# A change to a kernel

A Trainium2 kernel in raw Bass. Each change is traced through the code before it is run; then its result is given, and at the end why.

## The inputs

From the reference program:

~~~python
D_MODEL = 1024
BATCH = 1
SEQ = 256
DEPTH = 2
N_HEADS = 16
HEAD_DIM = D_MODEL // N_HEADS
N_KV_HEADS = 4
GROUP = N_HEADS // N_KV_HEADS
ROT_DIM = HEAD_DIM // 4
ROPE_THETA = 500000.0
WINDOW = 128
BLOCK = 128
CONV_WIDTH = D_MODEL
CONV_K = 3
D_FF = -(-8 * D_MODEL // (3 * 256)) * 256
Q_W = N_HEADS * HEAD_DIM
KV_W = N_KV_HEADS * HEAD_DIM
IN_COLS = Q_W + 2 * KV_W + 3 * CONV_WIDTH + 2 * D_MODEL
RMS_EPS = 1e-6
NEG_INF = -1e30
CHUNK = 64
N_A_LAYERS = DEPTH // 2
N_B_LAYERS = DEPTH - N_A_LAYERS
EPS = 1e-6
MA_HEADS = 8
MA_QK = 64
MA_V = D_MODEL // MA_HEADS
MA_CONV = 4
MA_QK_COLS = 2 * MA_HEADS * MA_QK
MA_PROJ = MA_QK_COLS + 2 * D_MODEL + 2 * MA_HEADS
SB_HEADS = 16
SB_DIM = D_MODEL // SB_HEADS
SB_BLOCK = 128
PEER_HEADS = 8
PEER_NKEYS = 128
PEER_EXPERTS = PEER_NKEYS * PEER_NKEYS
PEER_QDIM = 256
PEER_TOPK = 16
PEER_BLOCK = 128
_drawn_inputs = setup_inputs
def setup_inputs(seed=0):
    out = dict(first_inputs(seed))
    for name, value in second_inputs(seed + 1).items():
        if name != "x":
            out[name + "_2"] = value
    return out
def setup_inputs(seed=0):
    import zlib
    import numpy as np
    out = dict(_drawn_inputs(seed))
    spreads = {}
    factors = {'attn_sink': 8.0,
     'ada_b_2': 8.0,
     'norm_mix_g_2': 8.0,
     'norm_ffn_g_2': 8.0,
     'ma_hnorm_g_2': 8.0,
     'kv_ada_b_2': 8.0,
     'kv_norm_g_2': 8.0,
     'k_norm_g_2': 8.0,
     'sb_q_norm_g_2': 8.0}
    for name, (base, spread) in spreads.items():
        noise = np.random.default_rng([zlib.crc32(name.encode()), seed]).standard_normal(out[name].shape)
        drawn = base * np.exp(spread * noise) if base else spread * noise
        out[name] = __import__('jax').numpy.asarray(drawn.astype(out[name].dtype))
    for name, factor in factors.items():
        out[name] = (out[name] * factor).astype(out[name].dtype)
    return out
~~~

## The kernel

This version passes the check below. Parts that the changes do not touch are left out, as marked.

~~~python
import math
from contextlib import ExitStack
import numpy as np
import concourse.bass as bass
from concourse import mybir
F32 = mybir.dt.float32
F32R = mybir.dt.float32r
I32 = mybir.dt.int32
U32 = mybir.dt.uint32
ALU = mybir.AluOpType
ACT = mybir.ActivationFunctionType
AX = mybir.AxisListType
P = 128
D = 1024
SEQ = 256
NT = SEQ // P
KC = D // P
DEPTH = 2
# ... lines 19 to 25 left out
FC = D_FF // P
EPS = 1e-6
NEG = -1e30
R, B = 3, 4
# ... lines 30 to 40 left out
D_UNITS = 4 + 4 + 4 + 4 + 4 + FC - NT
# ... lines 42 to 55 left out
PEER_HEADS, NKEYS, TOPK = 8, 128, 16
# ... lines 57 to 59 left out
ADA_CHUNKS = 2 * 6 * KC + 2 * KC
ADA_LAYER = ADA_CHUNKS // DEPTH
KV_ADA = 2 * 6 * KC
# ... lines 63 to 75 stand in the diff
        out.append(r)
    return out
ROW = places_in_turn()
LAST_LENT = max(q for q in range(LENT) if ROW[q] in IN_WEIGHTS)
EARLIER = [[p for p in range(q) if ROW[p] == ROW[q]][-1:] for q in range(len(ROW))]
TURN = [ROW[:q + 1].count(ROW[q]) for q in range(len(ROW))]
PART = 2
LAST = DEPTH * NT * PICKS - 1
# ... lines 84 to 90 left out
FIRST_OF_SIDE = [tt * PICKS + SIDE[tt * PICKS:(tt + 1) * PICKS].index(s) for tt in range(DEPTH * NT) for s in range(2)]
LAST_OF_SIDE = [(tt + 1) * PICKS - 1 - SIDE[tt * PICKS:(tt + 1) * PICKS][::-1].index(s) for tt in range(DEPTH * NT) for s in range(2)]
# ... lines 93 to 95 left out
def counted(first, steps):
    out = []
    for name, n in steps:
# ... lines 99 to 105 stand in the diff
def choice(name, n, calls=1, quiet=0):
    whole, done, out = calls * sum(CHOICE_WORK) - quiet, -quiet, []
    for i, w in enumerate(calls * CHOICE_WORK):
        out.append(((name, i), n * max(0, done + w) // whole - n * max(0, done) // whole))
        done += w
    return out
def groups_of(t):
    return [(("core", i), CORE) for i in range(len(STICK_GROUPS[t]) + 2)]
def plan_of(t):
    out, q, step = ((3, 3, 48), (2, 2, 23))[t]
# ... lines 116 to 123 stand in the diff
N_MIX, N_FFN, N_KV, LCONV = 0, 2 * KC, 4 * KC, 5 * KC
NCOL2 = 5 * KC + LSTM_CONV * KC
PEER_A_UNITS = 8 + 8 + 8 + 2
# ... lines 127 to 129 left out
SLOTS_L, SLOTS_B, R2, SLOTS_T = 8, 12, 2, 12
# ... lines 131 to 133 left out
STICK_EARLIER = [[m for m in range(n) if STICK_BY[m] == STICK_BY[n]][-1:] for n in range(len(STICK_BY))]
LAST_IN_ROWS = max(n for n in range(len(STICK_BY)) if STICK_BY[n] == 2)
LATE_COLUMNS, LATE_ROWS_BACK = {2: (2, 4, 6, 8), 3: (10, 12, 14, 16)}, 20
# ... lines 137 to 143 stand in the diff
STICK_FULL = [DEPTH * A_UNITS + LSTM_A_UNITS + PEER_A_UNITS + TILE_A_UNITS * t + 11 for t in range(NT)]
def build(nc, ins, out):
    ctx = ExitStack()
    with ctx:
        def sem(name):
            return ctx.enter_context(nc.semaphore(name))
        def psum(name):
            return ctx.enter_context(nc.psum_tensor(name, [P, 512], F32))
        def sb(name, shape, dt=F32, stack=ctx):
            return stack.enter_context(nc.sbuf_tensor(name, shape, dt))
        def twice(name, shape, stack=ctx):
# ... lines 155 to 160 left out
        normed = ExitStack()
# ... lines 162 to 164 left out
        hT, hT_r = twice("hT", [P, KC, SEQ])
        wring, wring_r = twice("wring", [P, B, KC, COLS])
        adac = sb("adac", [P, ADA_CHUNKS])
# ... lines 168 to 171 left out
        modA = sb("modA", [P, 5, KC])
# ... lines 173 to 181 left out
        def sa(name, shape, dt=F32):
# ... lines 183 to 191 left out
        def st(name, shape, dt=F32):
# ... lines 193 to 203 left out
        S = st("S", [P, 2, NT, KEYS_AND_SINK])
# ... lines 205 to 235 left out
        def sl(name, shape, dt=F32):
# ... lines 237 to 258 left out
        def se(name, shape, dt=F32):
# ... lines 260 to 262 left out
        hrow = se("hrow", [P, NT, 2, D])
# ... lines 264 to 274 left out
        hilof = se("hilof", [P, 2, PICKS])
        se("w2_rest", [P, KC // 2 * COLS - 12 * P])
        ef = hilof
        eidx = se("eidx", [P, NT, PICKS], I32)
        wsum = se("wsum", [P, PEER_HEADS])
        wexp = se("wexp", [P, NT, PEER_HEADS, TOPK])
        dots = se("dots", [P, PICKS])
        gel = se("gel", [P, PICKS])
        ring_a = wring[:, R2:B].rearrange("p r k n -> p (r k n)").rearrange("p (r d) -> p r d", d=2 * D)
        ring_b = se("ring_b", [P, HALF_RING, 2 * D])
        diag = junk[:, :].rearrange("p (r n) -> p r n", n=HALF_TILE)
# ... lines 286 to 291 stand in the diff
        qp1 = sb("qp1", [P, 2 * PEER_HEADS, P], F32, early)
        early.close()
        qp = (sc1, qp1)
        def stick_weights(n):
# ... lines 296 to 298 left out
            if b == 2:
                rows = ring_c[:, :, :].rearrange("p r n -> p (r n)").rearrange("p (k n) -> p k n", n=COLS)
                return lambda k: rows[:, k, :]
            high = hrow[:, 1].rearrange("p s d -> p (s d)").rearrange("p (k n) -> p k n", n=COLS)
            return lambda k: high[:, k, :] if k < KC // 2 else w2_low[:, k - KC // 2, :]
        qpt = cand[:, :, :].rearrange("p h (a n) -> p (h a) n", a=2)
        def sk(name, shape, dt=F32):
            return sb(name, shape, dt)
        after = sk("after", [P, P])
        tri = sk("tri", [P, P])
        ones = sk("ones", [P, P])
        qkg = sk("qkg", [P, 2, SB_DIM])
# ... lines 311 to 317 stand in the diff
        az, sp_ = pair_in(cand, 0), pair_in(cand, 1)
        ls, ex = pair_in(sc, 0), pair_in(sc, 1)
        hkT = ex[:, :, :].rearrange("p a n -> p (a n)").rearrange("p (k n) -> p k n", n=P)
        krow, qrow = [v[:, :, :].rearrange("p a n -> p (a n)") for v in (sp_, ls)]
        def sqT(t):
            return hT[:, :, (1 - t) * P:(2 - t) * P]
        pd = [psum("pd0"), psum("pd1")]
        pa = [psum("pa0"), psum("pa1")]
        pr = [psum(f"pr{i}") for i in range(4)]
        psc, ppt, po = pr[0:2], pr[2], pr[3]
        w_in_slot = [sem(f"w_in_slot{i}") for i in range(B)]
# ... lines 329 to 333 left out
        pd_full, pd_free = sem("pd_full"), sem("pd_free")
        pa_full, pa_free = sem("pa_full"), sem("pa_free")
# ... lines 336 to 352 left out
        late_rows = sem("late_rows")
# ... lines 354 to 375 left out
        yT_ready = sem("yT_ready")
# ... lines 377 to 380 left out
        qp_ready, sc_ready, chosen = sem("qp_ready"), sem("sc_ready"), sem("chosen")
        g_arg, g_exp = sem("g_arg"), sem("g_exp")
# ... lines 383 to 388 stand in the diff
        dots_ready, halves_ready = sem("dots_ready"), sem("halves_ready")
        diag_ready, sums_full, sums_read = sem("diag_ready"), sem("sums_full"), sem("sums_read")
# ... lines 391 to 415 left out
        def place_of(j):
            return R if j == SLOTS_B - 2 else 1 if j == SLOTS_B - 1 else j % R
        def place(j):
            return wring[:, place_of(j)]
        @block.sync
        def _(sp):
# ... lines 422 to 425 left out
            def load(l, i):
# ... lines 427 to 434 left out
                sp.dma_start(slot(i)[:, 0:n, :].rearrange("p k n -> p (k n)"), src.rearrange("a p n -> p (a n)")).then_inc(w_in_slot[i % R], 16)
# ... lines 436 to 458 left out
            for j in range(SLOTS_B):
                if j == R:
                    small_lstm()
                if j == SLOTS_B - 3:
                    sp.wait_ge(mixed, 1)
# ... lines 464 to 466 left out
                sp.dma_start(place(j).rearrange("p k n -> p (k n)"), ins["w_lstm"][j]).then_inc(w_in_slot[place_of(j)], 16)
            sp.wait_ge(w_free, S2 + SLOTS_B + R)
            for m in range(NT * SLOTS_T):
# ... lines 470 to 484 left out
                elif b == 2:
                    if not STICK_EARLIER[m]:
                        sp.wait_ge(rows_free, LAST_LENT + 1)
                    sp.dma_start(ring_c[:, :, :].rearrange("p r n -> p (r n)"), which).then_inc(w2_in[b], 16)
                else:
                    if not STICK_EARLIER[m]:
                        sp.wait_ge(dots_ready, NT * PICKS // PART)
                    sp.dma_start(hrow[:, 1].rearrange("p s d -> p (s d)"), which[:, 0:2 * D]).then_inc(w2_in[b], 16)
                    sp.dma_start(w2_low[:, :, :].rearrange("p k n -> p (k n)"), which[:, 2 * D:4 * D]).then_inc(w2_in[b], 16)
# ... lines 494 to 506 left out
        def landed_b(j):
            r = place_of(j)
            return 16 if r == R else DEPTH * LANDED_LAYER[r] + 16 * (j // R + 1)
        @block.tensor
        def _(pe):
# ... lines 512 to 515 left out
            def mm(out_, lhsT, rhs, start, stop):
                m = nc.tensor.matmul(out_, lhsT, rhs, start=start, stop=stop)
                if not stop and owed[0]:
                    m.then_inc(w_free, 1)
                    owed[0] -= 1
                elif not stop and owed_half[0]:
                    m.then_inc(half_used, 1)
                    owed_half[0] -= 1
                return m
            def settle():
                for count, freed in ((owed, w_free), (owed_half, half_used)):
                    if count[0]:
                        pe.drain().then_inc(freed, count[0])
                        count[0] = 0
# ... lines 530 to 568 left out
            nd, na = [0], [0]
# ... lines 570 to 577 left out
            def bank_d():
                u = nd[0]
                nd[0] += 1
                pe.wait_ge(pd_free, u + 1)
                return pd[u % 2]
            def bank_a():
                u = na[0]
                na[0] += 1
                pe.wait_ge(pa_free, u + 1)
                return pa[u % 2]
# ... lines 588 to 594 left out
            for l in range(DEPTH):
# ... lines 596 to 644 left out
                for j in range(KC // 2):
                    if j == 2:
                        pe.wait_ge(pd_free, nd[0] + 2)
# ... lines 648 to 652 left out
                    m.then_inc(pa_full, 1)
                for j in range(KV_HEADS // 2):
# ... lines 655 to 658 left out
                    m.then_inc(pa_full, 1)
# ... lines 660 to 784 left out
                def first_columns():
# ... lines 786 to 790 left out
                    m.then_inc(pa_full, 1)
# ... lines 792 to 804 left out
                for i in range(FFN_S + 1, DOWN_S):
# ... lines 806 to 808 left out
                    for n in (2 * i, 2 * i + 1):
                        split(n)
                        for c in range(2):
# ... lines 812 to 814 left out
                            if n % 2:
                                m.then_inc(pd_full, 1)
# ... lines 817 to 828 left out
            def gate_row_half(c0, half):
# ... lines 830 to 834 left out
                m.then_inc(pa_full, 1)
# ... lines 836 to 838 left out
            def experts_first():
                def columns_of_tile(t):
                    pe.wait_ge(txn_ready, t + 1)
                    tile_columns(bank_d, pd_full, xn[:, t])
                def queries(t, j, after_column=lambda c: None):
                    m = SLOTS_L + j
                    if t == 0:
                        pe.wait_ge(w_in_slot[place_of(m)], landed_b(m))
                    b = bank_a()
                    for c in range(4):
                        for k in range(KC):
                            i = mm(b[:, c * P:(c + 1) * P], place(m)[:, k, c * P:(c + 1) * P], hT[:, k, t * P:(t + 1) * P],
                                   k == 0, k == KC - 1)
                        if c == 3:
                            i.then_inc(pa_full, 1)
# ... lines 854 to 867 stand in the diff
                            i.then_inc(late_rows, 1)
                    elif m % 2:
                        i.then_inc(pd_full, 1)
                def divided_queries(t, j):
                    queries(t, j, lambda c: weighted(0, EARLY_COLUMNS[t, j][c], False))
                b = bank_d()
                out_rows(b, 0, 12)
                out_rows(b, 0, 13)
                b = bank_d()
                out_rows(b, 0, 14)
                y_columns(1)
                out_rows(b, 0, 15)
# ... lines 880 to 907 stand in the diff
                for k, (_, c) in zip(EARLY_GATES, LATE_ROWS):
                    weighted(0, k, False)
                    gate_row(c * KC)
            def rows_back(t):
                for s in range(2):
                    cut = slice(t * P + s * HALF_TILE, t * P + (s + 1) * HALF_TILE)
                    for half in range(2):
                        b = bank_a()
                        for i in range(4):
                            for a in range(2):
                                m = nc.tensor.matmul(b[a * HALF_TILE:(a + 1) * HALF_TILE, i * P:(i + 1) * P], hT[:, 4 * half + i, cut], ident[:, :],
                                                     start=True, stop=True)
                        m.then_inc(pa_full, 1)
            def key_bank(q, q4):
# ... lines 922 to 928 left out
                m.then_inc(pa_full, 1)
            idle_products(WARM["lstm input"])
            for t in range(NT):
                for j in range(2):
# ... lines 933 to 943 left out
                    i.then_inc(pa_full, 1)
            for m in range(4, 8):
# ... lines 946 to 949 left out
                i.then_inc(pd_full, 1)
# ... lines 951 to 959 left out
            def gate_piece(p, part=None):
# ... lines 961 to 966 left out
                ks = range(KC // 2) if part is None else range(part * (KC // 4), (part + 1) * (KC // 4))
# ... lines 968 to 970 left out
                if m % 2:
                    i.then_inc(pd_full, 1)
# ... lines 973 to 987 left out
            def lstm_scores(h):
# ... lines 989 to 997 left out
                nc.tensor.matmul(pr[2 + h % 2][:, SEQ:3 * P], k_[:, P:SEQ], q_[:, P:SEQ], start=True, stop=True).then_inc(st_full, 1)
            def lstm_values(h):
# ... lines 1000 to 1004 left out
                nc.tensor.matmul(b[:, n:2 * n], Pl[:, h % 2, 2 * P:3 * P], vaug[:, 1, h, :], start=False, stop=True).then_inc(pa_full, 1)
# ... lines 1006 to 1018 left out
            def y_columns(t):
                for half in range(2):
# ... lines 1021 to 1025 left out
                    m.then_inc(pa_full, 1)
# ... lines 1027 to 1029 left out
            def weighted(tt, k, late=True):
                until = tt * PICKS + (multiplied(k) if late else k)
                while multiplied_rows[0] < until:
                    q = multiplied_rows[0]
                    both = q + 1 < min(until, PAIRED) and SIDE[q] != SIDE[q + 1]
                    multiplied_rows[0] += 2 if both else 1
                    if q % PICKS == 0 and tt:
                        pe.wait_ge(sums_read, tt)
                    pe.wait_ge(diag_ready, multiplied_rows[0])
                    for half in range(2):
                        for p in range(q, multiplied_rows[0]):
                            side = slice(SIDE[p] * HALF_TILE, (SIDE[p] + 1) * HALF_TILE)
                            m = nc.tensor.matmul(pr[half][side, :], diag[:, p % DIAGS, :], row(p)[:, D + half * 512:D + (half + 1) * 512],
                                                 start=p in FIRST_OF_SIDE, stop=p in LAST_OF_SIDE)
                            if half:
                                m.then_inc(rows_free, 1)
                            elif p == LAST:
                                m.then_inc(sums_full, 1)
                if k == PICKS:
                    pe.drain().then_inc(sums_full, 1)
# ... lines 1050 to 1062 left out
            def second_layer(t):
# ... lines 1064 to 1069 left out
                pe.wait_ge(thT_ready, NT + 2 * t + 1)
# ... lines 1071 to 1081 left out
                groups, g0, ks = STICK_GROUPS[t], STICK_BEFORE[t], t + 1
# ... lines 1083 to 1105 left out
                def stick_values(g):
# ... lines 1107 to 1116 left out
                    m.then_inc(pa_full if g in (len(groups) // 2 - 1, len(groups) - 1) else a_used, 1)
# ... lines 1118 to 1138 left out
                pe.wait_ge(thT_ready, NT + 2 * t + 2)
                def late_queries(j, after_column=lambda c: None):
# ... lines 1141 to 1143 left out
                    for c in range(4):
# ... lines 1145 to 1147 left out
                        if c == 3:
                            i.then_inc(pa_full, 1)
# ... lines 1150 to 1171 left out
        def _(act):
            act.sem_inc(pa_free, 2)
            act.sem_inc(pt_ready, 1)
            def squares(e, t):
# ... lines 1176 to 1178 left out
                nc.scalar.activation(rsx[:, t:t + 1], ssx[:, t:t + 1], ACT.Abs_reciprocal_sqrt, bias=EPS, scale=1.0 / D).then_inc(ss_ready, 1)
# ... lines 1180 to 1186 left out
            def take():
                u = na[0]
                na[0] += 1
                act.wait_ge(pa_full, u + 1)
                return pa[u % 2][:, :]
            def upper(l, n):
                act.wait_ge(half_used, l * HALVES + n + 1)
                i = n // 2
                if n % 2 == 0:
                    act.wait_ge(w_in_slot[i % R], landed_b(i) if l == DEPTH else l * LANDED_LAYER[i % R] + landed(i))
                cast_half(l, n)
            def tile_upper(l, n, t):
                for j in range(2):
                    c, cut = slice(4 * j, 4 * j + 4), slice(t * P, (t + 1) * P)
                    act.wait_ge(h_raw, 8 * l + 4 * n + 2 * t + j + 1)
                    nc.scalar.copy(hhi[:, c, cut] if n else x_hi[:, t, c, :], hT[:, c, cut]).then_inc(h_hi, 1)
            def tile_modulated(t):
                u = DEPTH * D_UNITS + 2 * t + 1
                act.wait_ge(pd_full, u + 1)
                for i in range(4):
                    c = 4 + i
                    nc.scalar.activation(hT[:, c, t * P:(t + 1) * P], pd[u % 2][:, i * P:(i + 1) * P], ACT.Identity,
                                         scale=modA[:, 0, c:c + 1], bias=adac[:, c:c + 1])
                act.drain().then_inc(hT_upper, 1)
                for j in range(2):
                    c, cut = slice(4 * j, 4 * j + 4), slice(t * P, (t + 1) * P)
                    if j == 0:
                        act.wait_ge(h_raw, 8 * DEPTH + t + 1)
                    nc.scalar.copy(x_hi[:, t, c, :], hT[:, c, cut]).then_inc(h_hi, 1)
            def v_rows(j, t):
                nc.scalar.copy(vaug[:, t, 4 * j:4 * j + 4, 0:LSTM_V], take().rearrange("p (h v) -> p h v", v=LSTM_V)).then_inc(pa_free, 1)
# ... lines 1218 to 1226 left out
            for l in range(DEPTH):
                def row_square(n, k):
# ... lines 1229 to 1235 left out
                    else:
                        nc.scalar.activation(rsm[:, t:t + 1], ssm[:, t, 1:2], ACT.Abs_reciprocal_sqrt, bias=ms[:, t:t + 1],
                                             scale=1.0 / D).then_inc(ssm_ready, 1)
                    act.drain()
                assert LEAD == 3
                for k, (t, c) in enumerate(((0, 0), (0, 1), (1, 0), (1, 1), (0, 2), (1, 2))):
                    if k >= 2:
                        upper(l, k + 2)
                    nc.scalar.copy(zrow[:, t, c * 512:(c + 1) * 512], take()).then_inc(pa_free, 1)
# ... lines 1245 to 1247 left out
                for j in range(4):
                    nc.scalar.copy(cbT[:, 2 * j:2 * j + 2, :].rearrange("p c n -> p (c n)"), take()).then_inc(pa_free, 1)
                    upper(l, 2 * CB_S + j + LEAD)
                for j in range(4):
                    nc.scalar.copy(qT[:, 2 * j:2 * j + 2, :].rearrange("p c n -> p (c n)"), take()).then_inc(pa_free, 1)
                for j in range(2):
                    nc.scalar.copy(kT[:, 2 * j:2 * j + 2, :].rearrange("p c n -> p (c n)"), take()).then_inc(pa_free, 1)
# ... lines 1255 to 1263 left out
                for s in range(16):
# ... lines 1265 to 1268 left out
                    if dst is not None:
                        if s // 4 == 2:
                            act.wait_ge(cc_free, l * 4 + j + 1)
                        nc.scalar.copy(dst[:, 2 * j:2 * j + 2, :].rearrange("p c n -> p (c n)"), take()).then_inc(pa_free, 1)
# ... lines 1273 to 1306 left out
                for u in range(FC):
# ... lines 1308 to 1311 left out
                    else:
                        act.wait_ge(pd_full, l * D_UNITS + D_UNITS - FC + u + 1)
                    act.wait_ge(silu_free, l * FC + u + 1)
                    nc.scalar.activation(silu[:, u % 2, :], (pr[u] if u < NT else pd[u % 2])[:, 0:SEQ], ACT.Silu).then_inc(silu_ready, 1)
                    if u % 2:
                        upper(l, FFN_H + u + LEAD)
                    if u == 3:
                        nc.scalar.copy(fhi[:, 0:2, :].rearrange("p c n -> p (c n)"), take()).then_inc(first_split, 1)
# ... lines 1320 to 1340 left out
                else:
# ... lines 1342 to 1344 left out
                    tile_modulated(1)
                    upper(l + 1, 3)
# ... lines 1347 to 1389 stand in the diff
                for k, (g, _) in zip(EARLY_GATES, LATE_ROWS):
                    gelus(0, k)
                    gate_rows(g)
            def gate_row_half(g, half):
                nc.scalar.copy(grows[:, g, half * 512:(half + 1) * 512], take()).then_inc(pa_free, 1)
# ... lines 1395 to 1397 left out
            def tile_squares(t, done, seeded=False):
                act.wait_ge(done, t + 1)
                nc.scalar.activation(xn[:, t, :], x[:, t, :], ACT.Square, accum_out=ssx[:, t:t + 1])
                if seeded:
                    act.drain()
                    nc.scalar.activation(rsx[:, t:t + 1], ssx[:, t:t + 1], ACT.Abs_reciprocal_sqrt, bias=EPS, scale=1.0 / D)
                act.drain().then_inc(tss_ready, 1)
            def rows_back(t):
                for s in range(2):
                    for half in range(2):
                        nc.scalar.copy(hrow[:, t, s, half * 512:(half + 1) * 512], take()).then_inc(pa_free, 1)
            def exponents(n, t, h0, h1):
                act.wait_ge(g_arg, n + 1)
                nc.scalar.activation(wexp[:, t, h0:h1], wexp[:, t, h0:h1], ACT.Exp).then_inc(g_exp, 1)
            gated = [0]
            def last_gelu(q):
                i, c = q % PICKS, CHOSEN[q // PICKS][q % PICKS]
# ... lines 1415 to 1417 left out
                nc.scalar.activation(gel[:, i:i + 1], gel[:, i:i + 1], ACT.Copy, scale=wexp[:, q // PICKS % NT, c // TOPK, c % TOPK:c % TOPK + 1])
                act.drain()
                act.wait_ge(rows_free, q - DIAGS + 1)
                nc.scalar.activation(diag[:, q % DIAGS, :], halves[:, :], ACT.Copy, scale=gel[:, i:i + 1]).then_inc(diag_ready, 1)
            def gelus(tt, k):
                while gated[0] < (tt * PICKS + k) // PART:
                    g = gated[0]
                    gated[0] += 1
                    p = g * PART % PICKS
                    if g * PART == PAIRED:
                        for q in range(PAIRED, LAST + 1):
                            last_gelu(q)
                        continue
                    act.wait_ge(dots_ready, g + 1)
                    nc.scalar.activation(gel[:, p:p + PART], dots[:, p:p + PART], ACT.Gelu)
                    act.drain()
                    for i in range(p, p + PART):
                        c = CHOSEN[g * PART // PICKS][i]
                        nc.scalar.activation(gel[:, i:i + 1], gel[:, i:i + 1], ACT.Copy,
                                             scale=wexp[:, g * PART // PICKS % NT, c // TOPK, c % TOPK:c % TOPK + 1])
                    act.drain()
                    for q in range(g * PART, (g + 1) * PART):
                        if q >= DIAGS:
                            act.wait_ge(rows_free, q - DIAGS + 1)
                        nc.scalar.activation(diag[:, q % DIAGS, :], halves[:, :], ACT.Copy, scale=gel[:, q % PICKS:q % PICKS + 1]).then_inc(diag_ready, 1)
# ... lines 1443 to 1463 left out
            nc.scalar.activation(gl[:, :], ge[:, :], ACT.Ln, bias=1.0).then_inc(if_log, 1)
            silu_columns(3)
            act.wait_ge(if_sum, 1)
            nc.scalar.activation(gm[:, :], gm[:, :], ACT.Exp, scale=-1.0).then_inc(if_exp, 1)
            upper(DEPTH, 12)
            upper(DEPTH, 13)
            def gate_tangents(w):
                u, t = 8 + w // 4 * NT + w % NT, w % NT
                act.wait_ge(pd_full, DEPTH * D_UNITS + u + 1)
                nc.scalar.activation(so[:, t, w // 4 * 512:(w // 4 + 1) * 512], pd[(DEPTH * D_UNITS + u) % 2][:, :], ACT.Tanh,
                                     scale=0.5).then_inc(pd_free, 1)
# ... lines 1475 to 1477 left out
            for h in range(LSTM_HEADS + 1):
                if h < LSTM_HEADS:
                    act.wait_ge(d_pre, h + 1)
                    nc.scalar.activation(Dt[:, h % 2, :], Dt[:, h % 2, :], ACT.Exp, scale=-1.0).then_inc(d_ready, 1)
# ... lines 1482 to 1511 left out
            act.wait_ge(yT_ready, 2 * NT)
# ... lines 1513 to 1518 left out
            def second_layer(t):
# ... lines 1520 to 1523 left out
                for n, dst in enumerate((krow[:, :], vrow[:, t], qrow[:, :])):
                    for j in range(2):
                        nc.scalar.copy(dst[:, j * 512:(j + 1) * 512], take()).then_inc(pa_free, 1)
# ... lines 1527 to 1529 left out
                for dst in (skT[:, :, cut], sqT(t)):
                    for half in range(2):
                        nc.scalar.copy(dst[:, 4 * half:4 * half + 4, :], take().rearrange("p (c n) -> p c n", n=P)).then_inc(pa_free, 1)
# ... lines 1533 to 1535 left out
                def logs(i):
# ... lines 1537 to 1543 left out
                    nc.scalar.activation(az[:, r, :], az[:, r, :], ACT.Ln, bias=1.0).then_inc(sL_ready, 1)
# ... lines 1545 to 1556 left out
                for half in range(2):
                    nc.scalar.copy(xn[:, t, half * 512:(half + 1) * 512], take()).then_inc(pa_free, 1)
                act.drain().then_inc(ty_rows, 1)
                gelus(tt, at["o"])
                for half in range(2):
                    nc.scalar.copy(hT[:, 4 * half:4 * half + 4, cut], take().rearrange("p (c n) -> p c n", n=P)).then_inc(pa_free, 1)
# ... lines 1563 to 1566 left out
                def late_query(j):
                    nc.scalar.copy(flat(qpt[:, 4 * j:4 * j + 4, :]), take()).then_inc(pa_free, 1)
                    act.drain().then_inc(qp_ready, 1)
                def late_key(j):
                    nc.scalar.copy(flat(sc[:, 4 * j:4 * j + 4, :]), take()).then_inc(pa_free, 1)
# ... lines 1572 to 1594 left out
            gelus(3, PICKS)
        @block.gpsimd
        def _(pool):
            pool.wait_ge(w_in_slot[0], 16)
# ... lines 1599 to 1602 left out
            with pool.Fori(0, ADA_CHUNKS // 2) as i:
                for a in range(2):
# ... lines 1605 to 1610 stand in the diff
                    for r in range(2):
                        if q == ROW.index(HALF_RING + 2 * r):
                            pool.wait_ge(w_free, S2 + SLOTS_B - 3 + r + R)
                    if q == RETURNED:
# ... lines 1615 to 1624 left out
        def _(dve):
            dve.sem_inc(pd_free, 2)
# ... lines 1627 to 1680 left out
            nd = [0]
            def take():
                u = nd[0]
                nd[0] += 1
                dve.wait_ge(pd_full, u + 1)
                return pd[u % 2]
# ... lines 1687 to 1689 left out
            def tile_raw(l, n, t):
                cut = slice(t * P, (t + 1) * P)
                for j in range(2):
# ... lines 1693 to 1695 left out
                    nc.vector.tensor_tensor(hT[:, c, cut], b[:, :].rearrange("p (c n) -> p c n", c=4), gb, ALU.mult).then_inc(pd_free, 1)
# ... lines 1697 to 1705 left out
            def shift(n):
                c = KV_ADA if n == 4 else ((n // 2) * 6 + 3 * (n % 2)) * KC
                return adac[:, c:c + KC]
            def lstm_raw(t):
# ... lines 1710 to 1716 left out
                dve.sem_inc(pd_free, 1)
                dve.wait_ge(hT_upper, t + 1)
                dve.sem_inc(pd_free, 1)
            def lstm_lower(t):
                cut = slice(t * P, (t + 1) * P)
                for j in range(2):
                    c = slice(4 * j, 4 * j + 4)
                    dve.wait_ge(h_hi, 8 * DEPTH + 2 * t + j + 1)
                    nc.vector.tensor_tensor(x_lo[:, c, cut], hT[:, c, cut], x_hi[:, t, c, :], ALU.subtract).then_inc(hT_ready, 1)
            dve.wait_ge(ident_in, 16)
            nc.vector.tensor_tensor(halves[:, :], ident[:, 0:HALF_TILE], ident[:, HALF_TILE:P], ALU.add).then_inc(halves_ready, 1)
# ... lines 1728 to 1737 left out
            for l in range(DEPTH):
                nada = [0]
                def modulation(n):
                    for _ in range(n):
# ... lines 1742 to 1744 left out
                        nc.vector.tensor_tensor_reduce(out=aring[:, j % 2, :], in0=aring[:, j % 2, :], in1=crow[:, :], scale=1.0, scalar=0.0,
                                                       op0=ALU.mult, op1=ALU.add, accum_out=adal[:, j:j + 1]).then_inc(ada_free, 1)
                def gained(n, k):
# ... lines 1748 to 1750 left out
                    nc.vector.tensor_tensor(gain_rows[:, t, cut], pr[2 * t + half][:, :], post_gain[:, n, cut], ALU.mult).then_inc(row_read, 1)
                def add_rows(n, t):
# ... lines 1753 to 1755 left out
                    nc.vector.scalar_tensor_tensor(x[:, t, :], gain_rows[:, t, :], rsm[:, t:t + 1], x[:, t, :], ALU.mult, ALU.add).then_inc(x_ready, 1)
# ... lines 1757 to 1991 left out
            def gated_half(t, g, half):
                c = slice(half * 512, (half + 1) * 512)
                b = take()
                nc.vector.tensor_tensor(xn[:, t, c], b[:, :], grows[:, g, c], ALU.mult).then_inc(pd_free, 1)
            def gated_sum(t, done):
                dve.drain()
                nc.vector.tensor_tensor(x[:, t, :], x[:, t, :], xn[:, t, :], ALU.add).then_inc(done, 1)
# ... lines 1999 to 2004 left out
            def tile_normed(t, k, seeded=False):
                dve.wait_ge(tss_ready, k + 1)
                if seeded:
                    nc.vector.tensor_scalar(rsv[:, 0:1], ssx[:, t:t + 1], 1.0 / D, EPS, ALU.mult, ALU.add)
                    refined(rsx[:, t:t + 1], rsv[:, 0:1])
                else:
                    rsqrt(rsx[:, t:t + 1], ssx[:, t:t + 1], D)
                nc.vector.tensor_scalar(xn[:, t, :], x[:, t, :], rsx[:, t:t + 1], None, ALU.mult).then_inc(txn_ready, 1)
            def tile_modulated(outs, between=lambda n: None):
                for half in range(2):
                    b = take()
                    for m, dst in outs:
                        for i in range(4):
                            c = 4 * half + i
                            nc.vector.tensor_scalar(dst[:, c, :], b[:, i * P:(i + 1) * P], modA[:, m, c:c + 1], shift(m)[:, c:c + 1],
                                                    ALU.mult, ALU.add)
                    dve.drain()
                    dve.sem_inc(pd_free, 1)
                    between(2)
                dve.sem_inc(thT_ready, 1)
# ... lines 2025 to 2044 left out
            def before_conv(j):
                b = take()
                nc.vector.tensor_copy(preT[:, 2 * j:2 * j + 2, LSTM_CONV - 1:], b[:, :].rearrange("p (c n) -> p c n", c=2)).then_inc(pd_free, 1)
# ... lines 2048 to 2146 left out
            def y_lower(t):
                for half in range(2):
# ... lines 2149 to 2156 left out
                    dve.sem_inc(yT_ready, 1)
# ... lines 2158 to 2161 left out
            for part in range(2):
                gate_of(1, 1, part)
            y_of(1)
            dve.wait_ge(grows_ready, 1)
            gated_half(0, 0, 0)
# ... lines 2167 to 2181 stand in the diff
            def top16(src, vals, idxs, lists, spread):
                for part in parts(lists, 2):
                    for i in part:
# ... lines 2185 to 2187 left out
                for part in parts(lists, 4):
                    for i in part:
# ... lines 2190 to 2203 left out
            def choose(n, t, spread=lambda: None):
# ... lines 2205 to 2258 left out
                nc.vector.tensor_tensor(eidx[:, t, p], ef[:, 0, p], ef[:, 1, p], ALU.add)
# ... lines 2260 to 2263 left out
                nc.vector.tensor_reduce(wsum[:, h], wexp[:, t, h], AX.X, ALU.add)
                dve.drain()
                nc.vector.reciprocal(wsum[:, h], wsum[:, h])
                dve.drain()
                nc.vector.tensor_tensor(wexp[:, t, h], wexp[:, t, h], wsum[:, h].unsqueeze(2).to_broadcast([P, nh, TOPK]), ALU.mult)
                dve.drain()
            dotted = [0]
            def dot(q):
                dve.wait_ge(row_in[ROW[q]], 16 * TURN[q])
                m = nc.vector.tensor_tensor_reduce(out=row(q)[:, 0:D], in0=row(q)[:, 0:D], in1=hrow[:, q // PICKS % NT, SIDE[q], :], scale=1.0,
                                                   scalar=0.0, op0=ALU.mult, op1=ALU.add, accum_out=dots[:, q % PICKS:q % PICKS + 1])
                if q % PART == PART - 1 or q >= PAIRED:
                    m.then_inc(dots_ready, 1)
            def picks(tt, k):
                while dotted[0] < tt * PICKS + k:
                    q = dotted[0]
                    dotted[0] += 1
                    dot(q)
# ... lines 2282 to 2287 left out
            def finish(tt):
# ... lines 2289 to 2297 left out
                nc.vector.tensor_tensor(x[:, t, :], x[:, t, :], xn[:, t, :], ALU.add)
                dve.drain()
                dve.sem_inc(experts_done, 1)
            def finish_last():
                for half in range(2):
                    c = slice(half * 512, (half + 1) * 512)
                    dve.wait_ge(sums_full, DEPTH * NT + half)
                    nc.vector.tensor_tensor(xn[:, NT - 1, c], pr[half][:, :], grows[:, 2, c], ALU.mult)
                    dve.drain()
# ... lines 2307 to 2312 stand in the diff
            choose(3, 1, spread_over(0, "choose"))
            picks(0, PICKS)
            finish(0)
            def second_layer(t):
                tt, at = 1 + t, PLAN[1 + t]
                cut = slice(t * P, (t + 1) * P)
                def upto(*names):
                    left = list(names)
                    return lambda n: picks(tt, at[left.pop(0)])
                def heads_normed(v, n, scale):
# ... lines 2323 to 2337 left out
                groups, g0, ks = STICK_GROUPS[t], STICK_BEFORE[t], t + 1
# ... lines 2339 to 2341 left out
                for i in range(len(groups) + 2):
                    picks(tt, at["core", i] - CORE // 2)
                    if 1 <= i <= len(groups):
# ... lines 2345 to 2348 left out
                        if g >= 2:
                            k = g - 2
                            if k == len(groups) // 2 - 1:
                                dve.wait_ge(pa_full, STICK_FULL[t])
# ... lines 2353 to 2378 left out
                between = spread_over(tt, "choose")
# ... lines 2380 to 2450 left out
~~~

## The check

Each version is built for the chip and then run in the instruction-level simulator with its race detector on. The run must end, and the outputs must be finite and agree with the reference within bounds. A version can fail by a data race, a semaphore race, a deadlock, NaN or inf, wrong values, a read of memory that it has not written, or a refusal by the build. The simulator fills memory that was never written with NaN and refuses most reads of bytes that still belong to an earlier tile. The race detector takes semaphore waits and drains, with what follows from them, as order. Queue order serves between TensorE's matmuls and transposes, except in the row-tile case below; on another engine it does not order a compute instruction's write after an earlier compute instruction's read, whatever the distance. It also counts as data races, when nothing orders them, two engines on one PSUM bank and 32-partition quadrant, reads included; two matmuls from different row tiles of one tiling mode into one bank and quadrant; and two Pool instructions in which different Q7 cores both read or both write the same 16 partitions, the cores being counted from each operand's start partition. A wait on an engine's compute instruction covers its earlier compute instructions. Most reads of SBUF or PSUM bytes last written under another tensor's name are refused, padding included.

## Change 1, to the kernel above

~~~diff
--- before.py
+++ after.py
@@ -63,13 +63,17 @@
 PICKS = PEER_HEADS * TOPK
 RING = 8
 HALF_RING = RING // 2
-PLACES, IN_QUERIES, IN_WEIGHTS = 10, (6, 7), (8, 9)
-QUERIES_UNTIL, LENT, RETURNED = 32, 2 * PICKS - 8, 2 * PICKS + 98
+PLACES, IN_FIRST, IN_QUERIES, IN_WEIGHTS, SPARE = 11, (4, 5), (6, 7), (8, 9), (10,)
+FIRST_UNTIL, QUERIES_UNTIL, SPARE_UNTIL, LENT, RETURNED = 20, 32, 44, 2 * PICKS - 8, 2 * PICKS + 98
 def places_in_turn():
-    order, out = [0, 1, 2, 3, 8, 9, 4, 5], []
+    order, out = [0, 1, 2, 3, 8, 9] + list(SPARE), []
     for q in range(DEPTH * NT * PICKS):
+        if q == FIRST_UNTIL:
+            order = list(IN_FIRST) + order
         if q == QUERIES_UNTIL:
             order = list(IN_QUERIES) + order
+        if q == SPARE_UNTIL:
+            order = [r for r in order if r not in SPARE]
         r = [r for r in order if not (LENT <= q < RETURNED and r in IN_WEIGHTS)][0]
         order.remove(r)
         order.append(r)
@@ -99,7 +103,8 @@
         first += n
         out.append((name, first))
     return dict(out)
-QUERIES_BY = ((0, 0), (0, 1), (1, 0), (0, 2), (0, 3), (1, 2), (1, 1), (1, 3))
+FIRST_HALF = KC // 2
+QUERIES_BY = ((0, 0), (0, 1), (0, 2), (0, 3), (1, 0), (1, 2), (1, 1), (1, 3))
 KEYS_BEFORE = (1, 2, 4, 8)
 CHOICE_WORK = (6, 6, 8, 8, 8, 8, 6, 6, 8, 8, 5, 5, 5, 5, 6, 6, 6, 6, 5, 5, 6, 6, 3, 9, 9, 9, 9, 9, 9, 2)
 SECOND_BEST = 21
@@ -116,8 +121,8 @@
     return counted(0, [("first", 2), ("norm", 2), ("cols", 4), ("col0", 2), ("col1", 2)] + [(("in", j), 3) for j in range(6)]
                    + [("heads", 2)] + groups_of(t) + [("o", 2), ("mid", 4 * t), ("out0", out), ("out1", out), ("fnorm", 2), ("fcols", 2), ("fcol0", 1), ("fcol1", 1)]
                    + [(("q", j), q) for j in range(2)] + [("keys", 4 - 2 * t)] + choice("choose", step, 2 - t))
-EARLY_COLUMNS = {(0, 2): (0, 0, 2, 4), (0, 3): (8, 10, 14, 16), (1, 2): (18, 20, 20, 24), (1, 1): (28, 30, 32, 34), (1, 3): (42, 44, 46, 48)}
-ROWS_BACK, EARLY_KEYS, EARLY_GATES = 40, (50, 52, 54, 56), (60, 64)
+EARLY_COLUMNS = {(0, 2): (0, 0, 0, 2), (0, 3): (2, 4, 4, 6), (1, 0): (12, 14, 16, 18), (1, 2): (20, 22, 24, 26), (1, 1): (30, 34, 38, 42), (1, 3): (46, 50, 54, 58)}
+ROWS_BACK, EARLY_KEYS, EARLY_GATES = 62, (64, 66, 68, 70), (74, 78)
 def multiplied(k):
     return k if k == PICKS else max(0, (k - 1) // PART * PART)
 S2 = DEPTH * SLOTS_A
@@ -137,7 +142,7 @@
 STICK_GROUPS = [[[h + p + 2 * i for i in range(4)] for h in (0, 8) for p in range(2)],
                 [[h + p + 2 * i for i in range(2)] for h in (0, 4, 8, 12) for p in range(2)]]
 STICK_BEFORE = [0, len(STICK_GROUPS[0])]
-PLAN = [counted(0, choice("part", 13, 1, sum(CHOICE_WORK) // 4) + [("between", 7)] + choice("rest", 25) + [("late", 13)] + choice("choose", 50)),
+PLAN = [counted(0, choice("part", 8, 1, sum(CHOICE_WORK) // 4) + [("summed", 2), ("normed", 2), ("between", 4)] + choice("rest", 25) + [("late", 31)] + choice("choose", 50)),
         plan_of(0), plan_of(1), counted(0, [("first", 2)] + choice("late", 40))]
 assert max(max(p.values()) for p in PLAN) <= PICKS
 BEGINS = [[min(p for p in range(PICKS) if h0 <= CHOSEN[tt][p] // TOPK < h1) for _, h0, h1 in CHOICES[tt]] for tt in range(DEPTH * NT)]
@@ -286,6 +291,8 @@
         assert DIAGS * HALF_TILE == D
         def row(q):
             r = ROW[q]
+            if r == SPARE[0]:
+                return hrow[:, 1].rearrange("p s d -> p (s d)")
             return (ring_b, ring_a, ring_c)[r // HALF_RING][:, r % HALF_RING, :]
         early = ExitStack()
         sc1 = sb("sc1", [P, 2 * PEER_HEADS, NKEYS], F32, early)
@@ -311,7 +318,7 @@
         vrow = sk("vrow", [P, NT, D])
         skT = sk("skT", [P, KC, SEQ])
         srs, sss = sk("srs", [P, SB_HEADS]), sk("sss", [P, SB_HEADS])
-        ring_c = sk("ring_c", [P, PLACES - RING, 2 * D])
+        ring_c = sk("ring_c", [P, len(IN_WEIGHTS), 2 * D])
         def pair_in(v, i):
             h = v[:, i * v.shape[1] // 2:(i + 1) * v.shape[1] // 2, :]
             return h.rearrange("p (a h) n -> p a (h n)", a=2)
@@ -383,6 +390,7 @@
         rows_free, wait_seen = sem("rows_free"), sem("wait_seen")
         w2_in, w2_free = [sem(f"w2_in{b}") for b in range(4)], sem("w2_free")
         tss_ready, txn_ready, thT_ready = sem("tss_ready"), sem("txn_ready"), sem("thT_ready")
+        high_columns = sem("high_columns")
         mixed, experts_done, stick_done = sem("mixed"), sem("experts_done"), sem("stick_done")
         ty_rows, tyT_ready = sem("ty_rows"), sem("tyT_ready")
         row_in = [sem(f"row_in{i}") for i in range(PLACES)]
@@ -854,14 +862,29 @@
                             owed[0] += t
                             settle()
                         after_column(c)
+                def first_queries():
+                    m = SLOTS_L
+                    pe.wait_ge(w_in_slot[place_of(m)], landed_b(m))
+                    b = bank_a()
+                    for k in range(KC):
+                        if k == 0:
+                            pe.wait_ge(thT_ready, 1)
+                        if k == FIRST_HALF:
+                            pe.wait_ge(high_columns, 1)
+                        for c in range(4):
+                            i = mm(b[:, c * P:(c + 1) * P], place(m)[:, k, c * P:(c + 1) * P], hT[:, k, 0:P],
+                                   k == 0 and c == 0, k == KC - 1 and c == 3)
+                    i.then_inc(pa_full, 1)
                 def keys(t, q4):
                     pe.wait_ge(qp_ready, QUERIES_BY.index((t, q4)) + 1)
                     key_bank(lambda hp, cut: qp[t][:, hp, cut], q4)
-                def out_rows(b, t, m):
+                def out_rows(b, t, m, ks=range(KC // 2)):
                     if t == 0:
                         split(m)
                     i = rows_product(b, of_lstm(m), tile_of(y_hi, t), tile_of(y_lo, t),
-                                     lambda k: k % 4 == 0 and pe.wait_ge(yT_ready, 2 * t + k // 4 + 1))
+                                     lambda k: k % 4 == 0 and pe.wait_ge(yT_ready, 2 * t + k // 4 + 1), ks)
+                    if KC // 2 - 1 not in ks:
+                        return
                     if t:
                         half_done(m)
                         if m % 2:
@@ -880,28 +903,31 @@
                 out_rows(pr[2], 1, 12)
                 out_rows(pr[2], 1, 13)
                 columns_of_tile(0)
-                out_rows(pr[3], 1, 14)
-                out_rows(pr[3], 1, 15)
+                out_rows(pr[3], 1, 14, range(KC // 4))
                 settle()
-                pe.wait_ge(thT_ready, 1)
-                queries(0, 0)
-                columns_of_tile(1)
+                first_queries()
+                out_rows(pr[3], 1, 14, range(KC // 4, KC // 2))
                 pe.wait_ge(experts_in, 32)
                 keys(0, 0)
                 queries(0, 1)
+                out_rows(pr[3], 1, 15)
+                settle()
+                keys(0, 1)
                 rows_back(0)
-                keys(0, 1)
-                pe.wait_ge(thT_ready, 2)
-                queries(1, 0)
                 divided_queries(0, 2)
                 keys(0, 2)
                 divided_queries(0, 3)
                 keys(0, 3)
-                divided_queries(1, 2)
-                divided_queries(1, 1)
+                weighted(0, PLAN[0]["part", len(CHOICE_WORK) - 1], False)
+                columns_of_tile(1)
+                weighted(0, PLAN[0]["summed"], False)
+                pe.wait_ge(thT_ready, 2)
+                pe.wait_ge(high_columns, 2)
+                for j in (0, 2, 1):
+                    divided_queries(1, j)
+                divided_queries(1, 3)
                 weighted(0, ROWS_BACK, False)
                 rows_back(1)
-                divided_queries(1, 3)
                 for q4 in range(4):
                     weighted(0, EARLY_KEYS[q4], False)
                     keys(1, q4)
@@ -1347,43 +1373,53 @@
                 assert na[0] == (l + 1) * A_UNITS + (1 if l + 1 == DEPTH else 0)
             def flat(v):
                 return v.rearrange("p c n -> p (c n)")
+            def high_modulated(t):
+                u = DEPTH * D_UNITS + 4 + 4 + 4 + 2 + 2 * t + 1
+                act.wait_ge(pd_full, u + 1)
+                for i in range(4):
+                    c = FIRST_HALF + i
+                    m = nc.scalar.activation(hT[:, c, t * P:(t + 1) * P], pd[u % 2][:, i * P:(i + 1) * P], ACT.Identity,
+                                             scale=modA[:, 1, c:c + 1], bias=adac[:, 3 * KC + c:3 * KC + c + 1])
+                m.then_inc(pd_free, 1)
+                act.drain().then_inc(high_columns, 1)
             def experts_first():
-                for t in range(NT):
-                    tile_squares(t, mixed, True)
+                tile_squares(0, mixed, True)
+                high_modulated(0)
                 def query(t, j):
                     nc.scalar.copy(flat(qp[t][:, 4 * j:4 * j + 4, :]), take()).then_inc(pa_free, 1)
                     act.drain().then_inc(qp_ready, 1)
                 def key(t, q4):
                     nc.scalar.copy(flat((sc, sc1)[t][:, 4 * q4:4 * q4 + 4, :]), take()).then_inc(pa_free, 1)
                     act.drain().then_inc(sc_ready, 1)
+                def divided_query(t, j):
+                    c = EARLY_COLUMNS[t, j]
+                    gelus(0, c[2])
+                    gelus(0, c[3])
+                    query(t, j)
                 query(0, 0)
                 key(0, 0)
                 query(0, 1)
                 exponents(0, 0, *CHOICES[0][0][1:])
+                key(0, 1)
                 rows_back(0)
-                key(0, 1)
-                query(1, 0)
-                gelus(0, EARLY_COLUMNS[0, 2][2])
-                query(0, 2)
-                gelus(0, EARLY_COLUMNS[0, 2][3])
+                divided_query(0, 2)
                 key(0, 2)
                 gelus(0, PLAN[0]["part", SECOND_BEST])
                 exponents(1, 0, *CHOICES[0][1][1:])
-                gelus(0, EARLY_COLUMNS[0, 3][2])
-                query(0, 3)
-                gelus(0, EARLY_COLUMNS[0, 3][3])
+                divided_query(0, 3)
                 key(0, 3)
-                gelus(0, EARLY_COLUMNS[1, 2][2])
-                query(1, 2)
-                gelus(0, EARLY_COLUMNS[1, 1][2])
-                query(1, 1)
-                gelus(0, EARLY_COLUMNS[1, 1][3])
+                gelus(0, PLAN[0]["part", len(CHOICE_WORK) - 1])
+                tile_squares(1, mixed)
+                gelus(0, PLAN[0]["summed"])
+                high_modulated(1)
+                divided_query(1, 0)
+                divided_query(1, 2)
                 gelus(0, PLAN[0]["rest", SECOND_BEST])
                 exponents(2, 0, *CHOICES[0][2][1:])
+                divided_query(1, 1)
+                divided_query(1, 3)
                 gelus(0, ROWS_BACK)
                 rows_back(1)
-                gelus(0, EARLY_COLUMNS[1, 3][2])
-                query(1, 3)
                 for q4 in range(4):
                     gelus(0, EARLY_KEYS[q4])
                     key(1, q4)
@@ -1605,6 +1641,7 @@
                     pool.wait_ge(ada_free, 2 * i + a + 1)
                     pool.sem_inc(wait_seen, 1)
                     pool.dma_start(aring[:, a, :], ins["ada_rows"][bass.ds(2 * i + a, 1)].rearrange("a p n -> p (a n)")).then_inc(ada_in[a], 16)
+            pool.wait_ge(late_rows, 2)
             for tt in range(DEPTH * NT):
                 for p in range(PICKS):
                     q = tt * PICKS + p
@@ -2167,15 +2204,22 @@
             y_lower(1)
             gated_half(0, 0, 1)
             gated_sum(0, mixed)
-            tile_normed(0, 0, True)
-            tile_modulated([(1, hT[:, :, 0:P])])
-            for half in range(2):
+            def low_modulated(t):
+                b = take()
+                nd[0] += 1
+                for c in range(FIRST_HALF):
+                    nc.vector.tensor_scalar(hT[:, c, t * P:(t + 1) * P], b[:, c * P:(c + 1) * P], modA[:, 1, c:c + 1], shift(1)[:, c:c + 1],
+                                            ALU.mult, ALU.add)
+                dve.drain()
+                dve.sem_inc(pd_free, 1)
+                dve.sem_inc(thT_ready, 1)
+            def late_gated(half):
                 c = slice(half * 512, (half + 1) * 512)
                 dve.wait_ge(late_rows, half + 1)
                 nc.vector.tensor_tensor(xn[:, 1, c], pr[2 + half][:, :], grows[:, 0, c], ALU.mult)
-            gated_sum(1, mixed)
-            tile_normed(1, 1, True)
-            tile_modulated([(1, hT[:, :, P:SEQ])])
+            tile_normed(0, 0, True)
+            low_modulated(0)
+            late_gated(0)
             def parts(lists, n):
                 k = len(lists)
                 return [lists[k * i // n:k * (i + 1) // n] for i in range(n)]
@@ -2307,6 +2351,12 @@
                     nc.vector.tensor_tensor(x[:, NT - 1, c], x[:, NT - 1, c], xn[:, NT - 1, c], ALU.add).then_inc(experts_done, 1)
             choose(0, 0)
             choose(1, 0, spread_over(0, "part"))
+            late_gated(1)
+            gated_sum(1, mixed)
+            picks(0, PLAN[0]["summed"])
+            tile_normed(1, 1)
+            picks(0, PLAN[0]["normed"])
+            low_modulated(1)
             picks(0, PLAN[0]["between"])
             choose(2, 0, spread_over(0, "rest"))
             picks(0, PLAN[0]["late"])
~~~

### Trace

1. Hunks in order.
- Places: ring place 10 (SPARE) is added, with new turn order and limits 20/32/44.
- QUERIES_BY, EARLY_COLUMNS, ROWS_BACK, EARLY_KEYS, EARLY_GATES and PLAN[0] are renumbered.
- `row(q)`: place 10 becomes `hrow[:, 1]`. `ring_c` keeps 2 rows.
- A new semaphore `high_columns` appears.
- PE: `first_queries` fills one `pa` bank k-outer, `out_rows` gets `ks`, and the issue order changes. `rows_back(0)` now follows `keys(0, 1)`.
- ACT: `high_modulated` takes the upper half of the hT columns from a `pd` bank. The order changes, with `rows_back(0)` after `key(0, 1)`.
- Pool: `wait_ge(late_rows, 2)` before the gathers.
- DVE: `low_modulated` and `late_gated` appear. Tile 1's sum, norm and modulation move after `choose(1, 0)`.

2. Places. For q=0..6 the places are 0,1,2,3,8,9,10. From q=7 they are reused in turn. At q=20 place 4 enters, and at q=32 place 6. `ROW.index(HALF_RING + 2 * r)` gives q=20 waiting for `w_free` S2+9+R and q=32 waiting for S2+10+R. Place 4 lies in `wring` slot 2, which holds j=8, the weights of queries j=0. Place 6 lies in slot 3, which holds j=10, the weights of j=2. PE runs `for j in (0, 2, 1)` for t=1, and each of these owes one release (`owed[0] += t`). The ninth release is thus j=8 and the tenth j=10, so the waits name the right slots.

3. Does `first_queries` accumulate properly? Only k=0, c=0 has start. As the Trainium skill's PSUM page states, start clears the bits of the whole bank over the quadrants written. c=1..3 at k=0 then find clear bits and overwrite, and k≥1 adds. All outputs cover 128 partitions and disjoint columns. The one completion increment follows the last matmul.

4. For the units of `columns_of_tile`, `pd_free` is now raised by two engines. Units 14 and 15 belong to `columns_of_tile(0)`. DVE frees 14 after its drain, ACT frees 15. Could ACT's increment satisfy the wait meant for bank 0? Unit 16 is requested in `columns_of_tile(1)`, after `pe.wait_ge(txn_ready, t + 1)` with value 2, which follows `low_modulated(0)` on DVE. PE also passed `high_columns` 1, raised by an ACT drain after ACT's `pd_free`. Both increments precede the wait. For tile 1, PE waits for `thT_ready` 2 and `high_columns` 2 before the queries. `nd[0] += 1` keeps DVE's unit count right. ACT's unit is D_UNITS*2+14+2t+1, that is 15 and 17, both `pd[1]`.

5. Can the new Pool wait hang? `late_rows` 2 comes from `out_rows(pr[3], 1, 15)`, issued after `keys(0, 0)` and `queries(0, 1)`. Those need `qp_ready` 1 and ACT's copies, and no gathered row. The partial call with `range(KC // 4)` returns before `half_done`. The body of `rows_product` is left out. No cycle shows.

6. Rows and dots. With 7 places, the dot of q=7 needs row 0 multiplied. PE reaches weighted 2 in `divided_queries(0, 2)` and 6 in (0, 3). "part" reaches 8, summed 10, normed 12, between 16. Dots 8 and 9 need rows 1 and 2 free, dot 11 needs row 4, and PE has passed 8 by `columns_of_tile(1)`. A middle trip: (1, 0) goes to 18, before q=20 needs its release. Last: (1, 1) reaches 42 and (1, 3) 58, while DVE reaches 41 at the end of "rest" and 72 at the end of "late". ACT's `gelus` follow the same numbers. The schedule drains.

7. Place 10 against `hrow[:, 1]`. The last spare gather is q<44. `rows_back(1)` on PE follows `weighted(0, ROWS_BACK, False)` with 62, so every spare row has been multiplied, and hence dotted, before ACT's `take()` lets the overwrite happen. A spare dot writes `hrow[:, 1]` and reads `hrow[:, 0]`, disjoint halves. Who used these bytes before `hrow` is left out; `late_rows` 2 covers the LSTM output reads that PE made.

8. `hrow[:, 0]` itself: who orders ACT's writes before DVE's dots? The write is `nc.scalar.copy(hrow[:, t, s, ...], take()).then_inc(pa_free, 1)`, which raises only `pa_free`, a semaphore PE waits on. The read is in `dot(q)`: `in1=hrow[:, q // PICKS % NT, SIDE[q], :]`, and its only wait is `row_in[ROW[q]]`. So the order must come from elsewhere. Before the change ACT ran `rows_back(0)` then `key(0, 1)`, whose `act.drain().then_inc(sc_ready, 1)` makes `sc_ready` 2 cover the copies. `KEYS_BEFORE = (1, 2, 4, 8)` suggests `choose(1, 0)` waits for exactly 2. Tile 1 has the same pattern: `rows_back(1)` precedes the `key(1, q4)` calls.

9. After the change ACT runs `key(0, 1)` and then `rows_back(0)`, so `sc_ready` 2 no longer covers the four copies. When is the first dot? "part" is `choice("part", 8, 1, sum // 4)`: the work sum is 206, quiet 51, whole 155. The first pick falls where 8*(done) reaches 155, done≥20, cumulative work 71. The sums run 6,12,20,28,36,44,50,56,64,72, so it is at i=9, inside the search of `choose(1, 0)`.

10. Does another wait intervene? `exponents(1, ...)` on ACT comes after `divided_query(0, 2)`, and its `g_exp` is needed only later than SECOND_BEST=21, so after i=9. `exponents(0, ...)` precedes `rows_back(0)`. `sc_ready` 3 comes from `key(0, 2)`, and ACT reaches it only after `gelus(0, 2)`, which needs `dots_ready` 1. So DVE could not wait for it before the first dots without a hang. The same holds for `qp_ready` from query (0, 2). The gather behind `row_in` depends on DVE's choice and `late_rows` 2, which PE raises before its `rows_back(0)` matmuls. `tss_ready` 2 and `high_columns` 2 come later. No printed line orders the copies before dots 0 and 1. The waits inside `choose` are left out, but a wait on a key count cannot cover this.

11. Other reads: `late_gated(1)` waits for `late_rows` 2 and reads `pr[3]` after PE finished; `tile_squares(1, mixed)` waits for `mixed` 2; the unseeded norm agrees on both engines. These are ordered.

12. Forecast: the fault met first is ACT writing `hrow[:, 0]` while DVE's first dots read it unordered, a data race on every schedule by the detector's rule, even if the timing happens to favour the copies. The remaining doubt is an unseen direct wait in the choice code.

Verdict before the run: it fails with a data race (chance of passing: 21 in 100).

### Result

The version failed with a data race.

~~~text
RaceCondition: Single-core race (core 0)
READ(hrow) without proper synchronization with prior op WRITE(hrow) which is Activation instruction #532, but this READ is only synchronized with Activation instructions through #531.
Prior Instruction I-11675 : ACT TensorCopy wait:S[pa_full]>=83 out=[dt.float32@hrow_set:[[4096, 128], [1, 512]]] in=[dt.float32@pa0_set:[[512, 128], [1, 512]]]  update:S[pa_free]++1
Current Instruction I-19694 : DVE TENSOR_TENSOR_REDUCE wait:S[row_in0]>=16 out=[dt.float32@ring_b_set:[[8192, 128], [1, 1024]], dt.float32@dots_set:[[128, 128], [1, 1]]] in=[dt.float32@ring_b_set:[[8192, 128], [1, 1024]], dt.float32@hrow_set:[[4096, 128], [1, 1024]], 0, 1] isa_opcode=174 verify=True op_name=TENSOR_TENSOR_REDUCE rd1_en=True subdim=0 shape=CustomDveShape.TTSS imm2=0.0 row=1 perf_max=0 stateful=False 
~~~

## Trying a fix

Steps 8 to 10 found this: ACT #532, the `hrow` copy from `pa0`, raises only `pa_free`; the DVE dot waits for `row_in0` and is ordered through #531. The repair must signal the copies' completion before dot 0; a separate signal keeps the moved key bank.

~~~diff
--- before.py
+++ after.py
@@ -392,4 +392,5 @@
         tss_ready, txn_ready, thT_ready = sem("tss_ready"), sem("txn_ready"), sem("thT_ready")
         high_columns = sem("high_columns")
+        hrow_ready = sem("hrow_ready")
         mixed, experts_done, stick_done = sem("mixed"), sem("experts_done"), sem("stick_done")
         ty_rows, tyT_ready = sem("ty_rows"), sem("tyT_ready")
@@ -1403,4 +1404,5 @@
                 key(0, 1)
                 rows_back(0)
+                act.drain().then_inc(hrow_ready, 1)
                 divided_query(0, 2)
                 key(0, 2)
@@ -2314,4 +2316,6 @@
             dotted = [0]
             def dot(q):
+                if q == 0:
+                    dve.wait_ge(hrow_ready, 1)
                 dve.wait_ge(row_in[ROW[q]], 16 * TURN[q])
                 m = nc.vector.tensor_tensor_reduce(out=row(q)[:, 0:D], in0=row(q)[:, 0:D], in1=hrow[:, q // PICKS % NT, SIDE[q], :], scale=1.0,
~~~

The drain completes all four copies before its increment, and dot 0 waits for it, so every later dot is ordered too. ACT and PE reach `rows_back(0)` without needing a dot, so the wait closes no cycle. Tile 1 keeps its `key` drains after `rows_back(1)`. The patch costs one semaphore, whose budget is not printed. The larger risk is a second race that this one hid, around place 10 or the shared `pd_free`. Chance of passing: 77 in 100.

The patched version passed the check.

The run confirms the missing order and that the added wait closes no cycle; the patched version was not run on a chip. The patch cures the fault and keeps the earlier `keys(0, 1)`, at the cost of one semaphore and a wait at dot 0. The forecast's "so every later dot is ordered too" is false: tile 1's dots read `hrow[:, 1]`, written by `rows_back(1)` after the signal. Later drains in `key(1, q4)` likely cover those copies.

## Why change 1 failed

The rule comes from the check: semaphore waits and drains, with what follows from them, give order between engines. An increment that only PE waits for gives DVE no order by itself; a DVE wait on something that PE signals after that wait, directly or through other engines, would give it, and so would a DVE wait on the increment of a later ACT drain, as in the patch.

In the earlier kernel the drain in `key(0, 1)` came after the copies, so `sc_ready` likely protected them, the wait in `choose` not being printed.

On a chip nothing ordered the pair either: the Trainium skill's architecture overview calls unsynchronized access to one memory a real hazard.

The trace in hindsight. Steps 8 to 10 decided it. The run of the failing version settles the doubt about an unseen wait in `choose`: none covered the copy.

Step 9 is false in its sums: "the work sum is 206, quiet 51, whole 155" should be 197, 49 and 148, and "done≥20, cumulative work 71" should be done at least 18.5, so cumulative work 68. The running sums 64 and 72 still put the first pick at i=9.

Steps 8 and 10 rested on guesses about left-out lines, namely that `choose(1, 0)` waits for exactly `sc_ready` 2 and where `g_exp` is awaited. Step 5 left `rows_product` unseen. The trace named no second fault, and the patched version showed none.

To carry over. When a change reorders two steps on one engine, check whether the later step's drain and increment was the only thing ordering the earlier step's accesses before another engine's conflicting ones, such as its writes before that engine's reads.
